# A change to a kernel

A Trainium2 kernel in Tile. Each change is traced through the code before it is run; then its result is given, and at the end why.

## The inputs

From the reference program:

~~~python
D_MODEL = 1024
BATCH = 1
SEQ = 2048
DEPTH = 1
ATT_HEADS = 8
ATT_KV_HEADS = 2
ATT_HEAD_DIM = 128
ATT_GROUP = ATT_HEADS // ATT_KV_HEADS
ROPE_THETA = 500000.0
ROPE_FRACTION = 4
IDX_HEADS = 4
IDX_DIM = 64
TOPK_MAX = 256
Q_BLOCK = 128
SSM_EXPAND = 2
SSM_D_INNER = SSM_EXPAND * D_MODEL
SSM_HEAD_DIM = 64
SSM_HEADS = SSM_D_INNER // SSM_HEAD_DIM
SSM_GROUPS = 4
SSM_STATE = 128
SSM_CONV = 4
SSM_CHUNK = 128
N_BRANCHES = 2
EPS = 1e-6
ATT_Q_DIM = ATT_HEADS * ATT_HEAD_DIM
ATT_KV_DIM = ATT_KV_HEADS * ATT_HEAD_DIM
ATT_ROT_DIM = ATT_HEAD_DIM // ROPE_FRACTION
IDX_ROT_DIM = IDX_DIM // ROPE_FRACTION
SSM_CONV_DIM = SSM_D_INNER + 2 * SSM_GROUPS * SSM_STATE
IN_SPLITS = (ATT_Q_DIM, ATT_KV_DIM, ATT_KV_DIM, ATT_Q_DIM, IDX_HEADS * IDX_DIM, IDX_DIM, IDX_HEADS,
             SSM_D_INNER, SSM_CONV_DIM, SSM_HEADS, N_BRANCHES * D_MODEL)
IN_DIM = sum(IN_SPLITS)
kernel_name = "hybrid_dsa_mamba2_gated_block"
_drawn_inputs = setup_inputs
def setup_inputs(seed: int = 0) -> dict:
    key = jax.random.key(seed)
    ks = jax.random.split(key, 24)
    nrm = jax.random.normal
    f32 = jnp.float32
    dt0 = jnp.exp(jax.random.uniform(ks[14], (DEPTH, SSM_HEADS), dtype=f32)
                  * (np.log(0.1) - np.log(0.001)) + np.log(0.001))
    return {
        "x": nrm(ks[0], (BATCH, SEQ, D_MODEL), f32),
        "c": nrm(ks[1], (BATCH, D_MODEL), f32),
        "positions": jnp.broadcast_to(jnp.arange(SEQ, dtype=jnp.int32)[None, :], (BATCH, SEQ)),
        "ada_w": nrm(ks[2], (DEPTH, D_MODEL, 3 * D_MODEL), f32) * (0.5 * D_MODEL ** -0.5),
        "ada_b": nrm(ks[3], (DEPTH, 3 * D_MODEL), f32) * 0.01,
        "norm_g": 1.0 + 0.1 * nrm(ks[4], (DEPTH, D_MODEL), f32),
        "w_in": nrm(ks[5], (DEPTH, D_MODEL, IN_DIM), f32) * D_MODEL ** -0.5,
        "q_norm_g": 1.0 + 0.1 * nrm(ks[6], (DEPTH, ATT_HEAD_DIM), f32),
        "k_norm_g": 1.0 + 0.1 * nrm(ks[7], (DEPTH, ATT_HEAD_DIM), f32),
        "idx_k_ln_g": 1.0 + 0.1 * nrm(ks[8], (DEPTH, IDX_DIM), f32),
        "idx_k_ln_b": 0.01 * nrm(ks[9], (DEPTH, IDX_DIM), f32),
        "conv_w": nrm(ks[10], (DEPTH, SSM_CONV, SSM_CONV_DIM), f32) * SSM_CONV ** -0.5,
        "conv_b": 0.01 * nrm(ks[11], (DEPTH, SSM_CONV_DIM), f32),
        "dt_bias": dt0 + jnp.log(-jnp.expm1(-dt0)),
        "a_log": jnp.log(jax.random.uniform(ks[12], (DEPTH, SSM_HEADS), f32, 1.0, 16.0)),
        "d_skip": 1.0 + 0.1 * nrm(ks[13], (DEPTH, SSM_HEADS), f32),
        "ssm_norm_g": 1.0 + 0.1 * nrm(ks[15], (DEPTH, SSM_D_INNER), f32),
        "w_branch_att": nrm(ks[16], (DEPTH, ATT_Q_DIM, D_MODEL), f32) * ATT_Q_DIM ** -0.5,
        "w_branch_ssm": nrm(ks[17], (DEPTH, SSM_D_INNER, D_MODEL), f32) * SSM_D_INNER ** -0.5,
        "w_out": nrm(ks[18], (DEPTH, D_MODEL, D_MODEL), f32) * D_MODEL ** -0.5,
    }
def setup_inputs(seed=0):
    import zlib
    import numpy as np
    out = dict(_drawn_inputs(seed))
    spreads = {}
    factors = {'ada_b': 8.0,
     'q_norm_g': 8.0,
     'k_norm_g': 8.0,
     'idx_k_ln_g': 8.0,
     'idx_k_ln_b': 42.59,
     'conv_b': 8.0,
     'd_skip': 5.792,
     'ssm_norm_g': 3.251}
    for name, (base, spread) in spreads.items():
        noise = np.random.default_rng([zlib.crc32(name.encode()), seed]).standard_normal(out[name].shape)
        drawn = base * np.exp(spread * noise) if base else spread * noise
        out[name] = jnp.asarray(drawn.astype(out[name].dtype))
    for name, factor in factors.items():
        out[name] = (out[name] * factor).astype(out[name].dtype)
    return out
~~~

## The kernel

This version passes the check below. Parts that the changes do not touch are left out, as marked.

~~~python
import math
from contextlib import ExitStack
import numpy as _np
import concourse.bass as bass
import concourse.tile as tile
from concourse import mybir
import concourse._compat as _compat
def _warn_once_fixed(msg, *args, **kwargs):
    pass
_compat.warn_once_per_call_stack = _warn_once_fixed
_compat.log.warn_once_per_call_stack = _warn_once_fixed
try:
# ... lines 13 to 19 left out
U8 = mybir.dt.uint8
I8 = mybir.dt.int8
AF = mybir.ActivationFunctionType
OP = mybir.AluOpType
AX = mybir.AxisListType
PSUM = bass.MemoryType.PSUM
DRAM = bass.MemoryType.DRAM
P = 128
D = 1024
KC = D // P
HD = 128
# ... lines 31 to 35 left out
SH = 32
SG = 4
SP = 64
EPS = 1e-6
# ... lines 40 to 42 left out
C_Q, C_K, C_V, C_ZA = 0, 1024, 1280, 1536
C_QI, C_DT, C_G = 2560, 8004, 8036
C_ZS, C_X, C_B, C_C = 2884, 4932, 6980, 7492
def inv_freq(rot):
    return _np.power(_np.float32(THETA), -(_np.arange(0, rot, 2, dtype=_np.float32) / _np.float32(rot))).astype(_np.float32)
class Layer:
    def __init__(self, ctx, tc, a, out):
        self.ctx, self.tc, self.nc, self.a, self.out = ctx, tc, tc.nc, a, out
        self.S = a["x"].shape[1]
        self.HT = self.S // 2
        self.NT = self.S // P
        self.topk = min(256, self.S // 4)
        self.dram = ctx.enter_context(tc.tile_pool(name="scratch", bufs=1, space=DRAM))
        self.const = ctx.enter_context(tc.tile_pool(name="const", bufs=1))
        self.bg, self.credit, self.done, self.ps = [], 0.0, set(), {}
    def pump(self, us):
        self.credit = min(self.credit + us, 40.0)
        while self.credit > 0 and self.bg:
            try:
                r = next(self.bg[0])
                if r == 0:
                    break
                self.credit -= r
            except StopIteration:
                self.bg.pop(0)
    def drain(self):
        while self.bg:
            try:
                if next(self.bg[0]) == 0:
                    raise RuntimeError("background work waits for what never comes")
            except StopIteration:
                self.bg.pop(0)
    def banks(self, ctx, name, side="left", **bufs):
# ... lines 76 to 78 left out
    def bank(self, tag):
        pool, n = self.ps[tag]
        return pool.tile([P, 512], F32, name=tag, tag=tag, bufs=n)
    def mm3(self, ps, sh, sl, mh, ml, start, stop):
        t = self.nc.tensor
        t.matmul(ps, sh, mh, start=start, stop=False)
        t.matmul(ps, sl, mh, start=False, stop=False)
        t.matmul(ps, sh, ml, start=False, stop=stop)
    def rsqrt(self, pool, v, n, eps=EPS, scale=1.0):
        nc = self.nc
        w = pool.tile([P, n], F32, name="rs_w", tag="rs_w", bufs=2)
        i = pool.tile([P, n], I32, name="rs_i", tag="rs_i", bufs=2)
        y = pool.tile([P, n], F32, name="rs_y", tag="rs_y", bufs=3)
        s = pool.tile([P, n], F32, name="rs_s", tag="rs_s", bufs=2)
        nc.vector.tensor_scalar(w, v, scale, eps, op0=OP.mult, op1=OP.add)
        nc.vector.tensor_scalar(i, w.bitcast(I32), 1, None, op0=OP.logical_shift_right)
        nc.vector.tensor_scalar(y.bitcast(I32), i, -1.0, 1597463007.0, op0=OP.mult, op1=OP.add)
        for _ in range(3):
            nc.vector.tensor_tensor(s, y, y, op=OP.mult)
            nc.vector.scalar_tensor_tensor(s, s, -0.5, w, op0=OP.mult, op1=OP.mult)
            nc.vector.scalar_tensor_tensor(y, s, 1.5, y, op0=OP.add, op1=OP.mult)
        return y
    def consts(self):
        nc, a, c = self.nc, self.a, self.const
        self.ident = c.tile([P, P], F32, name="ident")
        nc.gpsimd.memset(self.ident, 0.0)
        nc.gpsimd.affine_select(self.ident, self.ident, pattern=[[-1, P]], compare_op=OP.not_equal,
                                fill=1.0, base=0, channel_multiplier=1)
        self.ones = c.tile([P, P], F32, name="ones")
        nc.gpsimd.memset(self.ones, 1.0)
# ... lines 109 to 121 left out
        cp = tmp.enter_context(self.tc.tile_pool(name="cols", bufs=1))
        va = cp.tile([P, P], F32, name="va")
        vb = cp.tile([P, P], F32, name="vb")
        nc.vector.memset(va, 0.0)
        nc.vector.memset(vb, 0.0)
        nc.sync.dma_start(va[0:8], a["c"].rearrange("b (k p) -> (b k) p", p=P))
        nc.sync.dma_start(va[8:16], a["norm_g"].rearrange("b (k p) -> (b k) p", p=P))
        nc.sync.dma_start(va[16:32], a["ada_b"][:, 0:2 * D].rearrange("b (k p) -> (b k) p", p=P))
        pos_i = cp.tile([self.NT, P], I32, name="pos_i")
        nc.sync.dma_start(pos_i, a["positions"].rearrange("b (t p) -> (b t) p", p=P))
        nc.vector.tensor_copy(va[32:32 + self.NT], pos_i)
# ... lines 133 to 138 stand in the diff
        self.ca = c.tile([P, P], F32, name="ca")
        self.cb = c.tile([P, P], F32, name="cb")
        nc.vector.tensor_copy(self.ca, pt[:, 0:P])
        nc.vector.tensor_copy(self.cb, pt[:, P:2 * P])
        tmp.close()
        self.sc = c.tile([P, KC], F32, name="sc")
        nc.scalar.activation(self.sc, self.ca[:, 0:8], AF.Silu)
# ... lines 146 to 153 left out
        self.dtb = bcast("dtb", a["dt_bias"], SH)
        self.neg_a = bcast("neg_a", a["a_log"], SH)
        self.dsk = bcast("dsk", a["d_skip"], SH)
    def rope_tables(self):
        nc, c, NT = self.nc, self.const, self.NT
        nf = ROPE_HALF + IDX_HALF
        with self.tc.tile_pool(name="rope", bufs=1) as p:
            inv = p.tile([P, nf], F32, name="inv")
            for i, v in enumerate(list(inv_freq(2 * ROPE_HALF)) + list(inv_freq(2 * IDX_HALF))):
                nc.gpsimd.memset(inv[:, i:i + 1], float(v))
            ang = p.tile([P, NT, nf], F32, name="ang")
            for t in range(NT):
                nc.vector.tensor_scalar(ang[:, t], inv, self.ca[:, 32 + t:33 + t], None, op0=OP.mult)
            two_pi = 2 * math.pi
            c1 = 6.28125
            c2 = float(_np.float32(_np.round((two_pi - c1) * 2 ** 18) / 2 ** 18))
            c3 = float(_np.float32(two_pi - c1 - c2))
            self.cos = c.tile([P, NT, nf], F32, name="cos")
            self.sin = c.tile([P, NT, nf], F32, name="sin")
            for tab, turn in ((self.sin, 0.0), (self.cos, 0.25)):
                n = p.tile([P, NT, nf], F32, name="n")
                r = p.tile([P, NT, nf], F32, name="r")
                ni = p.tile([P, NT, nf], I32, name="ni")
                nc.vector.tensor_scalar(n, ang, 1.0 / two_pi, turn, op0=OP.mult, op1=OP.add)
                nc.vector.tensor_copy(ni, n)
                nc.vector.tensor_copy(n, ni)
                nc.vector.scalar_tensor_tensor(r, n, -c1, ang, op0=OP.mult, op1=OP.add)
                nc.vector.scalar_tensor_tensor(r, n, -c2, r, op0=OP.mult, op1=OP.add)
                nc.vector.scalar_tensor_tensor(r, n, -c3, r, op0=OP.mult, op1=OP.add)
                if turn:
                    nc.vector.tensor_scalar(r, r, two_pi * turn, None, op0=OP.add)
                m = p.tile([P, NT, nf], F32, name="m")
                nc.vector.tensor_scalar(m, r, math.pi, -two_pi, op0=OP.is_gt, op1=OP.mult)
                nc.vector.tensor_tensor(r, r, m, op=OP.add)
                nc.vector.tensor_scalar(m, r, -math.pi, two_pi, op0=OP.is_lt, op1=OP.mult)
# ... lines 189 to 261 stand in the diff
        lo = self.wpool.tile([P, 512], F32R, name="w_lo", tag="w_lo", bufs=self.wb)
        nc.scalar.copy(hi[:, :cols], raw[:, :cols])
        self.w_eng.tensor_tensor(lo[:, :cols], raw[:, :cols], hi[:, :cols].bitcast(F32), op=OP.subtract)
        return hi, lo
    def w_tok(self, segs):
        cols = sum(n for _, n in segs)
        res = []
        for k in range(KC):
            raw = self.wpool.tile([P, 512], F32, name="w_raw", tag="w_raw", bufs=3)
            o = 0
            for c0, n in segs:
                self.nc.sync.dma_start(raw[:, o:o + n], self.a["w_in"][0, k * P:(k + 1) * P, c0:c0 + n])
                o += n
            hi, lo = self.split_w(raw, cols)
            res.append((hi[:, :cols], lo[:, :cols]))
        return res
    def w_strip(self, c0):
        res = []
        w = self.a["w_in"][0].rearrange("(k p) c -> p k c", p=P)
        for j in range(2):
            raw = self.wpool.tile([P, 512], F32, name="w_raw", tag="w_raw", bufs=3)
            self.nc.sync.dma_start(raw.rearrange("p (k c) -> p k c", k=4), w[:, 4 * j:4 * j + 4, c0:c0 + P])
            hi, lo = self.split_w(raw)
            for k in range(4):
                res.append((hi[:, k * P:(k + 1) * P], lo[:, k * P:(k + 1) * P]))
        return res
    def proj_tok(self, w, t):
        cols = w[0][0].shape[1]
        ps = self.bank("mm")
        hi, lo = self.h[t // 4]
        s = slice((t % 4) * P, (t % 4 + 1) * P)
        for k in range(KC):
            self.mm3(ps[:, :cols], hi[:, k, s], lo[:, k, s], w[k][0], w[k][1], k == 0, k == KC - 1)
        return ps
    def proj_strip(self, w, s):
        ps = self.bank("mm")
        hi, lo = self.h[s]
        for k in range(KC):
            self.mm3(ps, w[k][0], w[k][1], hi[:, k], lo[:, k], k == 0, k == KC - 1)
        return ps
    def rope(self, pool, x1, x2, t0, nt, half, heads):
        nc = self.nc
        o = 0 if half == ROPE_HALF else ROPE_HALF
        sh = [P, nt, heads, half]
        cos = self.cos[:, t0:t0 + nt, None, o:o + half].to_broadcast(sh)
        sin = self.sin[:, t0:t0 + nt, None, o:o + half].to_broadcast(sh)
        t = [pool.tile([P, nt * heads * half], F32, name=f"ro{i}", tag=f"ro{i}", bufs=1).rearrange(
            "p (t h d) -> p t h d", t=nt, h=heads) for i in range(4)]
        nc.vector.tensor_tensor(t[0], x1, cos, op=OP.mult)
        nc.vector.tensor_tensor(t[1], x2, sin, op=OP.mult)
        nc.vector.tensor_tensor(t[2], x2, cos, op=OP.mult)
# ... lines 313 to 329 stand in the diff
            qh = qs.rearrange("p t (h d) -> p t h d", d=ID)
            self.rope(p, qh[..., 0:IDX_HALF], qh[..., IDX_HALF:2 * IDX_HALF], t0, 4, IDX_HALF, IH)
            qd = self.dram.tile([4 * P, 256], F32, name=f"qi{hf}_{g}")
            nc.scalar.dma_start(qd.rearrange("(t p) c -> p t c", p=P), qs)
            for i in range(4):
                self.qi[t0 + i] = qd[i * P:(i + 1) * P]
            kd = p.tile([P, 4, 2, ID], F32, name="kd", bufs=1)
            k = kd[:, :, 0]
            mu = p.tile([P, 4], F32, name="mu", bufs=2)
            var = p.tile([P, 4], F32, name="var", bufs=2)
            nc.vector.tensor_reduce(mu, e[:, :, 256:320], axis=AX.X, op=OP.add)
            nc.vector.tensor_scalar(mu, mu, 1.0 / ID, None, op0=OP.mult)
            nc.vector.tensor_tensor(k, e[:, :, 256:320], mu[:, :, None].to_broadcast([P, 4, ID]), op=OP.subtract)
            sq = kd[:, :, 1]
            nc.vector.tensor_tensor(sq, k, k, op=OP.mult)
            nc.vector.tensor_reduce(var, sq, axis=AX.X, op=OP.add)
            r = self.rsqrt(p, var, 4, scale=1.0 / ID)
            nc.vector.tensor_tensor(k, k, r[:, :, None].to_broadcast([P, 4, ID]), op=OP.mult)
            nc.vector.tensor_tensor(k, k, self.lng[:, None, :].to_broadcast([P, 4, ID]), op=OP.mult)
            nc.vector.tensor_tensor(k, k, self.lnb[:, None, :].to_broadcast([P, 4, ID]), op=OP.add)
            kh = kd[:, :, 0:1]
            self.rope(p, kh[..., 0:IDX_HALF], kh[..., IDX_HALF:2 * IDX_HALF], t0, 4, IDX_HALF, 1)
            nc.vector.tensor_copy(kd[:, :, 1], k)
            ps = self.bank("tr")
            for i in range(4):
                nc.tensor.transpose(ps[:, i * P:(i + 1) * P], kd[:, i].rearrange("p a d -> p (a d)"), self.ident)
            cs = slice(t0 * P, (t0 + 4) * P)
            h = p.tile([P, 512], F32R, name="kih", bufs=1)
            nc.scalar.copy(h[64:128], ps[64:128])
            nc.scalar.copy(self.kk[0:64, cs], ps[0:64])
            nc.vector.tensor_tensor(self.kk[64:128, cs], ps[64:128], h[64:128].bitcast(F32), op=OP.subtract)
    def pieces(self, n):
        res, o = [], 0
# ... lines 363 to 376 left out
        ps = self.bank("tr")
# ... lines 378 to 382 left out
        nc.vector.tensor_tensor(ql, ps, qh.bitcast(F32), op=OP.subtract)
# ... lines 384 to 399 left out
    def scores_of(self, blocks, tag):
        buf = self.spool.tile([P, 2048], F32, name="score" + tag, bufs=1)
        sc, o = [], 0
# ... lines 403 to 409 left out
    def count(self, sc, thr, op, cnt):
        for i, x in enumerate(sc):
            n = x.shape[1]
            junk = self.spool.tile([P, 2048], U8, name="junk", bufs=1)
            t = thr if isinstance(thr, float) else thr[:, i:i + 1]
            self.nc.vector.tensor_scalar(junk[:, :n], x, t, 0.0, op0=op, op1=OP.add, accum_out=cnt[:, i:i + 1])
    def search_exact(self, sc):
        nc, nb, k = self.nc, len(sc), float(self.topk)
        T, cand, acc = (self.small(nb, I32, n) for n in ("T", "cand", "accept"))
# ... lines 419 to 429 left out
    def search_sign(self, sc):
        nc, nb, k = self.nc, len(sc), float(self.topk)
        T, cand, acc = (self.small(nb, I32, n) for n in ("sT", "scand", "saccept"))
# ... lines 433 to 436 left out
        def signs(thr):
            for i, x in enumerate(sc):
                n = x.shape[1]
                junk = self.spool.tile([P, 2048], I8, name="sjunk", bufs=1)
                nc.scalar.activation(junk[:, :n], x, AF.Sign, scale=-1.0, bias=thr[:, i:i + 1],
                                     accum_out=sg[:, i:i + 1])
        nc.vector.memset(T, 0)
        signs(T.bitcast(F32))
        nc.vector.tensor_tensor(acc, sg, lim, op=OP.is_le)
        nc.vector.tensor_scalar(T, acc, 1.0, None, op0=OP.subtract)
# ... lines 447 to 453 left out
        one, lo, hi, c = (self.small(nb, I32, n) for n in ("s_one", "s_lo", "s_hi", "s_c"))
        nc.vector.tensor_scalar(one, T, 0.0, None, op0=OP.is_ge)
        nc.vector.tensor_scalar(one, one, 2.0, -1.0, op0=OP.mult, op1=OP.add)
        nc.vector.tensor_scalar(lo, T, 0xFFFF, None, op0=OP.bitwise_and)
        nc.vector.tensor_scalar(hi, T, 16, 0xFFFF, op0=OP.logical_shift_right, op1=OP.bitwise_and)
        nc.vector.tensor_tensor(lo, lo, one, op=OP.add)
        nc.vector.tensor_scalar(c, lo, 65535.5, None, op0=OP.is_ge)
        nc.vector.tensor_tensor(hi, hi, c, op=OP.add)
        nc.vector.tensor_scalar(c, lo, 0.0, None, op0=OP.is_lt)
        nc.vector.tensor_tensor(hi, hi, c, op=OP.subtract)
        nc.vector.tensor_scalar(lo, lo, 0xFFFF, None, op0=OP.bitwise_and)
        nc.vector.tensor_scalar(hi, hi, 16, None, op0=OP.logical_shift_left)
        nc.vector.tensor_tensor(cand, hi, lo, op=OP.bitwise_or)
# ... lines 467 to 502 left out
    def select(self, bd, ba):
# ... lines 504 to 510 left out
        T = [None, None]
# ... lines 512 to 523 left out
    def qk_norm(self, src, t0, nt, heads, g):
        nc, p = self.nc, self.work
        ss = p.tile([P, nt * heads], F32, name="qss", tag="qss", bufs=2)
        xh = src.rearrange("p t (h d) -> p t h d", d=HD)
        for t in range(nt):
            for h in range(heads):
                junk = p.tile([P, HD], BF16, name="qjunk", tag="qjunk", bufs=1)
# ... lines 531 to 537 left out
    def kv(self, hf):
        nc, p = self.nc, self.work
        nt = self.HT // P
        w = self.w_tok([(C_K, 512)])
        for t in range(0, nt, 2):
# ... lines 543 to 554 left out
            for h in range(2):
                pt = self.bank("tr")
                for i in range(2):
                    nc.tensor.transpose(pt[:, i * P:(i + 1) * P], ke[:, i, h * HD:(h + 1) * HD], self.ident)
                kh = p.tile([P, 256], F32R, name="kh", bufs=1)
                kl = p.tile([P, 256], F32R, name="kl", bufs=1)
                nc.scalar.copy(kh, pt[:, :256])
                nc.vector.tensor_tensor(kl, pt[:, :256], kh.bitcast(F32), op=OP.subtract)
                nc.scalar.dma_start(self.k_hi[hf][h, :, t * P:(t + 2) * P], kh.bitcast(F32))
                nc.scalar.dma_start(self.k_lo[hf][h, :, t * P:(t + 2) * P], kl.bitcast(F32))
            self.pump(10.0 * self.rate - 4.5)
    def queries(self, hf):
        nc, p = self.nc, self.work
        nt = self.HT // P
        for c in range(2):
            w = self.w_tok([(C_Q + 512 * c, 512)])
            for t in range(0, nt, 2):
                qe = p.tile([P, 2, 512], F32, name="qe", bufs=2)
                for i in range(2):
                    ps = self.proj_tok(w, t + i)
                    nc.scalar.copy(qe[:, i], ps)
# ... lines 576 to 578 left out
                self.pump(10.4 * self.rate - 4.0)
    def z_ssm(self, hf):
        nc, p = self.nc, self.work
        nt = self.HT // P
        for c in range(4):
            w = self.w_tok([(C_ZS + 512 * c, 512)])
            for t in range(nt):
                ps = self.proj_tok(w, t)
                e = p.tile([P, 512], F32, name="ev", tag="ev", bufs=2)
# ... lines 588 to 640 stand in the diff
        m = nt * SH
        with self.tc.tile_pool(name=f"dts{hf}", bufs=1, side="right") as p:
            x = self.dt[hf].rearrange("p t h -> p (t h)")
            u = p.tile([P, m], F32, name="u")
            z = p.tile([P, m], F32, name="z")
            z2 = p.tile([P, m], F32, name="z2")
            nc.scalar.activation(u, x, AF.Abs)
            nc.scalar.activation(u, u, AF.Exp, scale=-1.0)
# ... lines 649 to 661 left out
            adt = p.tile([P, nt, SH], F32, name="adt")
            nc.vector.tensor_tensor(adt, self.dt[hf], self.neg_a[:, None, :].to_broadcast([P, nt, SH]), op=OP.mult)
            adt = adt.rearrange("p t h -> p (t h)")
            ps = self.bank("bg")
            nc.tensor.matmul(ps[:, :m], self.tri, adt, start=True, stop=True)
            ac = c.tile([P, nt, SH], F32, name="acum", tag="acum", bufs=1)
            acf = ac.rearrange("p t h -> p (t h)")
            nc.vector.tensor_copy(acf, ps[:, :m])
            ps = self.bank("bg")
            nc.tensor.matmul(ps[:, :m], self.ones, adt, start=True, stop=True)
            ea = c.tile([P, nt, SH], F32, name="ea", tag="ea", bufs=1)
            cd = c.tile([P, nt, SH], F32, name="cd", tag="cd", bufs=1)
# ... lines 674 to 681 left out
            for o in range(0, m, P):
                pt = self.bank("tr")
# ... lines 684 to 687 left out
    def ssd(self, hf):
        nt = self.HT // P
        for c in range(nt):
            first = hf == 0 and c == 0
            last = hf == 1 and c == nt - 1
            ss = self.ssd_pool.tile([P, SG], F32, name="sss", bufs=2)
# ... lines 694 to 701 left out
    def ssd_group(self, hf, c, g, first, last, ss):
        nc, p = self.nc, self.ssd_pool
        ac, ea, cd, ds = self.sv[hf]
        tk = slice(c * P, (c + 1) * P)
# ... lines 706 to 713 left out
        r0 = c * SH + 8 * g
        nc.sync.dma_start(e, self.acT[hf][r0:r0 + 8].rearrange("h l -> (h l)")[None, :].to_broadcast([P, 8 * P]).rearrange(
            "p (h l) -> p h l", h=8))
        bT, cT, bt = (p.tile([P, P], F32, name=n, bufs=2) for n in ("bT", "cT", "bt"))
# ... lines 718 to 720 left out
        x = p.tile([P, 512], F32, name="sx", bufs=2)
        z = p.tile([P, 512], F32, name="sz", bufs=2)
        nc.sync.dma_start(x, self.xs[hf][tk, g * 512:(g + 1) * 512])
        nc.sync.dma_start(z, self.zs[hf][tk, g * 512:(g + 1) * 512])
        ch, cl, bh, bl = (p.tile([P, P], F32R, name=n, bufs=2) for n in ("ch", "cl", "bh", "bl"))
# ... lines 726 to 730 left out
        nc.scalar.activation(e, e, AF.Exp, scale=-1.0)
        ps = self.bank("bg")
# ... lines 733 to 770 left out
        nc.scalar.activation(z, y, AF.Square, accum_out=ss)
# ... lines 772 to 774 left out
        tk = slice(c * P, (c + 1) * P)
        nc.vector.tensor_scalar(y, y, r, None, op0=OP.mult)
        pt = self.bank("tr")
# ... lines 778 to 784 left out
        nc, HT, nt = self.nc, self.HT, self.HT // P
        p = self.apool
        res = {}
# ... lines 788 to 798 left out
        HT = self.HT
        res = [(0, o, o, m) for o, m in self.pieces(min(n, HT))]
# ... lines 801 to 805 left out
        nt = self.HT // P
        hf, t = divmod(b, nt)
        n = (b + 1) * P
        tk = slice(t * P, (t + 1) * P)
# ... lines 810 to 816 left out
        pt = self.bank("tr")
# ... lines 818 to 822 left out
        nc.vector.tensor_tensor(ql, pt, qh.bitcast(F32), op=OP.subtract)
# ... lines 824 to 851 left out
        nt = self.HT // P
# ... lines 853 to 890 left out
        u, sc, steps = start(0)
        for _ in sc:
# ... lines 893 to 909 left out
    def prep_w(self, pool, tag, bufs, src, g=None):
# ... lines 911 to 913 left out
        hi = p.tile([P, 512], F32R, name=tag + "h", tag=tag + "h", bufs=bufs)
        lo = p.tile([P, 512], F32R, name=tag + "l", tag=tag + "l", bufs=bufs)
# ... lines 916 to 930 left out
    def split_m(self, src, shape=None):
# ... lines 932 to 934 left out
        hi = p.tile([P, 512], F32R, name="bmh", bufs=4)
        lo = p.tile([P, 512], F32R, name="bml", bufs=4)
        nc.scalar.copy(hi, raw)
        nc.vector.tensor_tensor(lo, raw, hi.bitcast(F32), op=OP.subtract)
        return hi, lo
    def branches(self):
        nc, p = self.nc, self.tp
        sbs = self.S // 512
# ... lines 943 to 945 left out
        for mh in range(2):
            for s in range(sbs):
                hf, ls = divmod(s, sb_h)
                tk = slice(ls * 512, (ls + 1) * 512)
                mg = [None] * 4
                nxt_e, nxt_l = [], []
                for br, (nk, ws) in enumerate(((8, early), (16, late))):
                    acc = [self.bank(f"br{i}") for i in range(4)]
                    for k in range(nk):
                        h, l = self.split_m((self.oT if br == 0 else self.yT)[hf][k * P:(k + 1) * P, tk])
                        for i in range(4):
                            cs = slice(i * P, (i + 1) * P)
# ... lines 958 to 960 left out
                    for i in range(4):
                        m0 = br * D + mh * 512 + i * P
                        g = p.tile([P, 512], F32, name="bg", bufs=4)
# ... lines 964 to 967 left out
                        else:
# ... lines 969 to 971 left out
                            r0 = mh * 512 + i * P
# ... lines 973 to 975 left out
        self.ws = [early, late]
    def output(self):
        nc, p = self.nc, self.tp
        gate = p.tile([P, D], F32, name="gate")
        nc.sync.dma_start(gate, self.gate_d.to_broadcast([P, D]))
        for t in range(self.NT):
            s, i = divmod(t, 4)
            tk = slice(i * P, (i + 1) * P)
            m = [self.split_m(self.mT[s][j * 512:(j + 1) * 512, tk].rearrange("(k c) l -> c k l", c=P), 4)
                 for j in range(2)]
            for c in range(2):
                cs = slice(c * 512, (c + 1) * 512)
                x = p.tile([P, 512], F32, name="bg", bufs=4)
# ... lines 989 to 1000 left out
        while not all(k in self.done for k in keys):
            yield 0
    def phase_bg(self):
        tc = self.tc
        yield from self.wait("idx")
# ... lines 1006 to 1008 left out
        for hf, part in enumerate((rounds[:cut], rounds[cut:])):
            with tc.tile_pool(name=f"search{hf}", bufs=1, side="right") as self.spool:
                for bd, ba in part:
                    yield from self.select(bd, ba)
            yield from self.wait(f"ssm{hf}")
            self.ssd_scalars(hf)
            yield 8.0
            with tc.tile_pool(name=f"ssd{hf}", bufs=1, side="right") as self.ssd_pool:
                yield from self.ssd(hf)
        yield from self.wait("att")
# ... lines 1019 to 1023 left out
    def batches(self, blocks):
        left, res = sorted(blocks, reverse=True), []
        while left:
            g, room = [], 16
            for b in list(left):
                if b + 1 <= room:
                    g.append(b)
                    room -= b + 1
                    left.remove(b)
            res.append(g)
        return res
    def run(self):
        nc, tc, S, HT = self.nc, self.tc, self.S, self.HT
        nt = HT // P
        d = self.dram.tile
        self.qi, self.dt, self.sv = {}, {}, {}
        h2 = range(2)
        self.q = [d([HT, D], F32, name=f"q{i}") for i in h2]
        self.k_hi = [d([2, HD, HT], F32, name=f"khi{i}") for i in h2]
        self.k_lo = [d([2, HD, HT], F32, name=f"klo{i}") for i in h2]
        self.v_hi = [d([HT, 256], F32, name=f"vhi{i}") for i in h2]
        self.v_lo = [d([HT, 256], F32, name=f"vlo{i}") for i in h2]
        self.za = [d([D, HT], F32, name=f"za{i}") for i in h2]
        self.gt = [d([2 * D, HT], F32, name=f"gt{i}") for i in h2]
        self.zs = [d([HT, 2 * D], F32, name=f"zs{i}") for i in h2]
        self.xs = [d([HT, 2 * D], F32, name=f"xs{i}") for i in h2]
        self.bT = [d([512, HT], F32, name=f"bT{i}") for i in h2]
        self.cT = [d([512, HT], F32, name=f"cT{i}") for i in h2]
        self.bt = [d([HT, 512], F32, name=f"bt{i}") for i in h2]
        self.acT = [d([nt * SH, P], F32, name=f"acT{i}") for i in h2]
        self.oT = [d([D, HT], F32, name=f"oT{i}") for i in h2]
        self.yT = [d([2 * D, HT], F32, name=f"yT{i}") for i in h2]
# ... lines 1056 to 1061 stand in the diff
        kkp = self.ctx.enter_context(tc.tile_pool(name="kkp", bufs=1, side="right"))
# ... lines 1063 to 1107 stand in the diff
            self.attention()
            self.drain()
        banks.close()
        self.banks(self.ctx, "ps_end", br0=2, br1=2, br2=2, br3=2)
        self.wbp = self.ctx.enter_context(tc.tile_pool(name="wb", bufs=1))
        self.tp = self.ctx.enter_context(tc.tile_pool(name="tail", bufs=1))
        self.branches()
        self.output()
_INS = ['x', 'c', 'positions', 'ada_w', 'ada_b', 'norm_g', 'w_in', 'q_norm_g', 'k_norm_g', 'idx_k_ln_g', 'idx_k_ln_b',
# ... lines 1117 to 1121 left out
def kernel(**inputs):
    import concourse.bacc as _bacc
    from concourse.bass_utils import run_bass_kernel_spmd as _run
    nc = _bacc.Bacc("TRN2", target_bir_lowering=False, num_devices=1)
    arrays, aps = {}, {}
    for name in _INS:
        v = _np.ascontiguousarray(inputs[name])
        arrays[f"in_{name}_dram"] = v
        aps[name] = nc.dram_tensor(f"in_{name}_dram", v.shape, mybir.dt.from_np(v.dtype), kind="ExternalInput").ap()
    shape = inputs["x"].shape
    out = nc.dram_tensor("out_0_dram", shape, F32, kind="ExternalOutput").ap()
# ... lines 1133 to 1136 left out
~~~

## The check

Each version is built for the chip and then run in the instruction-level simulator with its race detector on. The run must end, and the outputs must be finite and agree with the reference within bounds. A version can fail by a data race, a semaphore race, a deadlock, NaN or inf, wrong values, a read of memory that it has not written, or a refusal by the build. The simulator fills memory that was never written with NaN and refuses most reads of bytes that still belong to an earlier tile. Tile gives a tile its slot at its first write; tiles of one tag take their slots in the order in which the code first writes them, while other ready work may be reordered; a deadlock over slots is found when the kernel is built. The race detector takes semaphore waits and drains, with what follows from them, as order. Queue order serves between TensorE's matmuls and transposes, except in the row-tile case below; on another engine it does not order a compute instruction's write after an earlier compute instruction's read, whatever the distance. It also counts as data races, when nothing orders them, two engines on one PSUM bank and 32-partition quadrant, reads included; two matmuls from different row tiles of one tiling mode into one bank and quadrant; and two Pool instructions in which different Q7 cores both read or both write the same 16 partitions, the cores being counted from each operand's start partition. A wait on an engine's compute instruction covers its earlier compute instructions. Most reads of SBUF or PSUM bytes last written under another tensor's name are refused, padding included.

## Change 1, to the kernel above

~~~diff
--- before.py
+++ after.py
@@ -133,6 +133,7 @@
         nc.sync.dma_start(va[48:64], a["ssm_norm_g"].rearrange("b (k p) -> (b k) p", p=P))
         nc.sync.dma_start(vb[0:96], a["conv_w"].rearrange("b t (k p) -> (b t k) p", p=P))
         nc.sync.dma_start(vb[96:120], a["conv_b"].rearrange("b (k p) -> (b k) p", p=P))
+        nc.sync.dma_start(vb[120:128], a["ada_b"][:, 2 * D:].rearrange("b (k p) -> (b k) p", p=P))
         pt = self.bank("mm")
         nc.tensor.transpose(pt[:, 0:P], va, self.ident)
         nc.tensor.transpose(pt[:, P:2 * P], vb, self.ident)
@@ -189,73 +190,83 @@
                 nc.vector.tensor_tensor(r, r, m, op=OP.add)
                 nc.vector.tensor_scalar(r, r, 3.1415925, -3.1415925, op0=OP.min, op1=OP.max)
                 nc.scalar.activation(tab, r, AF.Sin)
-    def modulation(self):
+    def mod_load(self, pool, part):
+        res = []
+        for k in range(KC):
+            w = pool.tile([P, D], F32, name="adaw", tag="adaw", bufs=8)
+            self.nc.sync.dma_start(w, self.a["ada_w"][0, k * P:(k + 1) * P, part * D:(part + 1) * D])
+            res.append(w)
+        return res
+    def mod_cols(self, w, ps):
+        for i in range(KC):
+            for k in range(KC):
+                self.nc.tensor.matmul(ps[:, i:i + 1], w[k][:, i * P:(i + 1) * P], self.sc[:, k:k + 1], start=k == 0,
+                                      stop=k == KC - 1)
+    def modulation(self, pool):
         nc, c = self.nc, self.const
         self.shift = c.tile([P, KC], F32, name="shift")
         self.amp = c.tile([P, KC], F32, name="amp")
-        mod = c.tile([P, 2 * KC], F32, name="mod")
-        self.gate_d = self.dram.tile([1, D], F32, name="gate_d")
-        with self.tc.tile_pool(name="ada", bufs=1) as p:
-            def piece(j):
-                acc = p.tile([P, 512], F32, name="acc", bufs=2)
-                for k in range(KC):
-                    w = p.tile([P, 512], F32, name="w", bufs=8)
-                    nc.sync.dma_start(w, self.a["ada_w"][0, k * P:(k + 1) * P, j * 512:(j + 1) * 512])
-                    if k == 0:
-                        nc.vector.tensor_scalar(acc, w, self.sc[:, 0:1], None, op0=OP.mult)
-                    else:
-                        nc.vector.scalar_tensor_tensor(acc, w, self.sc[:, k:k + 1], acc, op0=OP.mult, op1=OP.add)
-                ps = self.bank("mm")
-                nc.tensor.matmul(ps, self.ones, acc, start=True, stop=True)
-                return ps
-            for j in range(4):
-                ps = piece(j)
-                for i in range(4):
-                    scr = p.tile([P, P], F32, name="scr", bufs=2)
-                    nc.vector.scalar_tensor_tensor(scr, ps[:, i * P:(i + 1) * P], 1.0, self.ident, op0=OP.mult,
-                                                   op1=OP.mult, accum_out=mod[:, 4 * j + i:4 * j + i + 1])
-            nc.vector.tensor_tensor(mod, mod, self.ca[:, 16:32], op=OP.add)
-            nc.vector.tensor_copy(self.shift, mod[:, 0:KC])
-            nc.vector.scalar_tensor_tensor(self.amp, mod[:, KC:], 1.0, self.ca[:, 8:16], op0=OP.add, op1=OP.mult)
-            def gate():
-                gb = p.tile([1, D], F32, name="gb")
-                nc.sync.dma_start(gb, self.a["ada_b"][:, 2 * D:])
-                for j in (4, 5):
-                    ps = piece(j)
-                    s = slice((j - 4) * 512, (j - 3) * 512)
-                    nc.vector.tensor_tensor(gb[:, s], gb[:, s], ps[0:1], op=OP.add)
-                nc.sync.dma_start(self.gate_d, gb)
-            gate()
-    def norm_half(self, hf, hb=2):
-        nc = self.nc
+        for part in range(2):
+            ps = self.bank("mm")
+            self.mod_cols(self.mod_load(pool, part), ps)
+            b = self.ca[:, 16 + 8 * part:24 + 8 * part]
+            if part == 0:
+                nc.vector.tensor_tensor(self.shift, ps[:, 0:KC], b, op=OP.add)
+            else:
+                nc.vector.tensor_tensor(self.amp, ps[:, 0:KC], b, op=OP.add)
+                nc.vector.scalar_tensor_tensor(self.amp, self.amp, 1.0, self.ca[:, 8:16], op0=OP.add, op1=OP.mult)
+    def mod_gate(self, pool):
+        nc, p = self.nc, pool
+        ps = self.bank("tr")
+        self.mod_cols(self.mod_load(pool, 2), ps)
+        g = p.tile([P, P], F32, name="gcol")
+        nc.vector.memset(g, 0.0)
+        nc.vector.tensor_tensor(g[:, 0:KC], ps[:, 0:KC], self.gb, op=OP.add)
+        pt = self.bank("tr")
+        nc.tensor.transpose(pt[:, 0:P], g, self.ident)
+        nc.vector.tensor_copy(g[0:KC], pt[0:KC, 0:P])
+        nc.sync.dma_start(self.gate_d.rearrange("b (k p) -> (b k) p", p=P), g[0:KC])
+    def x_pair(self, row):
+        nc, p = self.nc, self.xpool
+        x = p.tile([P, 2, D], F32, name="x", bufs=self.xb)
+        nc.sync.dma_start(x, self.a["x"][0, row:row + 2 * P, :].rearrange("(t p) d -> p t d", p=P))
+        ss = p.tile([P, 2], F32, name="ss", bufs=2)
+        for t in range(2):
+            junk = p.tile([P, 512], F32, name="h", bufs=2)
+            nc.scalar.activation(junk.bitcast(U8)[:, 0:D], x[:, t], AF.Square, accum_out=ss[:, t:t + 1])
+        r = self.rsqrt(p, ss, 2, scale=1.0 / D)
+        for t in range(2):
+            nc.vector.tensor_scalar(x[:, t], x[:, t], r[:, t:t + 1], None, op0=OP.mult)
+        return x
+    def h_steps(self, h, x, half, tags):
+        nc, p = self.nc, self.xpool
+        hi, lo = h
+        cs = slice(half * 256, half * 256 + 256)
+        for k in range(0, KC, 2):
+            ps = self.bank(tags[(k // 2) % len(tags)])
+            for j in range(2):
+                for t in range(2):
+                    o = j * 256 + t * P
+                    nc.tensor.transpose(ps[:, o:o + P], x[:, t, (k + j) * P:(k + j + 1) * P], self.ident)
+            e = p.tile([P, 512], F32, name="h", bufs=2).rearrange("p (j l) -> p j l", j=2)
+            for j in range(2):
+                nc.scalar.activation(e[:, j], ps[:, j * 256:(j + 1) * 256], AF.Identity,
+                                     bias=self.shift[:, k + j:k + j + 1], scale=self.amp[:, k + j:k + j + 1])
+            nc.vector.tensor_copy(hi[:, k:k + 2, cs], e)
+            nc.vector.tensor_tensor(lo[:, k:k + 2, cs], e, hi[:, k:k + 2, cs].bitcast(F32), op=OP.subtract)
+            yield
+    def h_new(self):
         sbs = self.HT // 512
-        res = []
-        with self.tc.tile_pool(name="xn", bufs=1) as p:
-            for s in range(sbs):
-                hi = self.hpool.tile([P, KC, 512], F32R, name="h_hi", tag="h_hi", bufs=sbs)
-                lo = self.hpool.tile([P, KC, 512], F32R, name="h_lo", tag="h_lo", bufs=sbs)
-                ss = p.tile([P, 4], F32, name="ss", bufs=2)
-                xs = []
-                for t in range(4):
-                    x = p.tile([P, D], F32, name="x", bufs=4)
-                    r0 = hf * self.HT + s * 512 + t * P
-                    nc.sync.dma_start(x, self.a["x"][0, r0:r0 + P, :])
-                    junk = p.tile([P, D], U8, name="junk", bufs=1)
-                    nc.scalar.activation(junk, x, AF.Square, accum_out=ss[:, t:t + 1])
-                    xs.append(x)
-                r = self.rsqrt(p, ss, 4, scale=1.0 / D)
-                for t in range(4):
-                    nc.vector.tensor_scalar(xs[t], xs[t], r[:, t:t + 1], None, op0=OP.mult)
-                for k in range(KC):
-                    ps = self.bank("mm")
-                    for t in range(4):
-                        nc.tensor.transpose(ps[:, t * P:(t + 1) * P], xs[t][:, k * P:(k + 1) * P], self.ident)
-                    h = p.tile([P, 512], F32, name="h", bufs=hb)
-                    nc.scalar.activation(h, ps, AF.Identity, bias=self.shift[:, k:k + 1], scale=self.amp[:, k:k + 1])
-                    nc.vector.tensor_copy(hi[:, k], h)
-                    nc.vector.tensor_tensor(lo[:, k], h, hi[:, k].bitcast(F32), op=OP.subtract)
-                res.append((hi, lo))
-        self.h = res
+        return tuple(self.hpool.tile([P, KC, 512], F32R, name=n, tag=n, bufs=sbs) for n in ("h_hi", "h_lo"))
+    def h_gen(self, s, row, tags):
+        x = [self.x_pair(row)]
+        yield
+        h = self.h_new()
+        for half in range(2):
+            if len(x) < 2 and half == 2 - self.xb:
+                x.append(self.x_pair(row + 256))
+            yield from self.h_steps(h, x[half], half, tags)
+        self.h[s] = h
     def split_w(self, raw, cols=512):
         nc = self.nc
         hi = self.wpool.tile([P, 512], F32R, name="w_hi", tag="w_hi", bufs=self.wb)
@@ -313,17 +324,20 @@
         nc.vector.tensor_tensor(t[3], x1, sin, op=OP.mult)
         nc.vector.tensor_tensor(x1, t[0], t[1], op=OP.subtract)
         nc.vector.tensor_tensor(x2, t[2], t[3], op=OP.add)
-    def indexer_inputs(self, hf, w):
+    def indexer_inputs(self, hf, w, g, beside):
         nc, p = self.nc, self.work
         nt = self.HT // P
-        self.dt[hf] = self.const.tile([P, nt, SH], F32, name=f"dt{hf}")
-        for g in range(nt // 4):
+        if hf not in self.dt:
+            self.dt[hf] = self.const.tile([P, nt, SH], F32, name=f"dt{hf}")
+        if True:
             t0 = hf * nt + 4 * g
             e = p.tile([P, 4, 324], F32, name="ie", bufs=1)
             for i in range(4):
                 ps = self.proj_tok(w, 4 * g + i)
                 nc.scalar.copy(e[:, i], ps[:, 0:324])
                 nc.vector.tensor_tensor(self.dt[hf][:, 4 * g + i], ps[:, 324:356], self.dtb, op=OP.add)
+                for _ in range(2):
+                    next(beside, None)
             nc.vector.tensor_scalar(self.wix[:, t0:t0 + 4], e[:, :, 320:324], IH ** -0.5, None, op0=OP.mult)
             qs = e[:, :, 0:256]
             nc.vector.tensor_scalar(qs, qs, ID ** -0.5, None, op0=OP.mult)
@@ -588,53 +602,61 @@
                 nc.scalar.activation(e, ps, AF.Silu)
                 nc.scalar.dma_start(self.zs[hf][t * P:(t + 1) * P, c * 512:(c + 1) * 512], e)
                 self.pump(5.2 * self.rate)
-    def strips(self, hf, c0, n, func, dst):
+    def strip_jobs(self, hf, kind):
+        if kind == "xbc":
+            return [(C_X + j * P, self.xbc_unit, (hf, j)) for j in range(24)]
+        return ([(C_ZA + j * P, self.gate_unit, (hf, j, AF.Silu, self.za[hf])) for j in range(8)] +
+                [(C_G + j * P, self.gate_unit, (hf, j, AF.Sigmoid, self.gt[hf])) for j in range(16)])
+    def strips(self, jobs):
+        for c0, unit, args in jobs:
+            w = self.w_strip(c0)
+            for s in range(self.HT // 512):
+                unit(self.proj_strip(w, s), s, *args)
+    def strip_block(self, jobs, ws, s, beside=iter(())):
+        for (_, unit, args), w in zip(jobs, ws):
+            unit(self.proj_strip(w, s), s, *args)
+            for _ in range(-(-10 // len(jobs))):
+                next(beside, None)
+        for _ in beside:
+            pass
+    def gate_unit(self, ps, s, hf, j, func, dst):
         nc, p = self.nc, self.work
-        for j in range(n):
-            w = self.w_strip(c0 + j * P)
-            for s in range(self.HT // 512):
-                ps = self.proj_strip(w, s)
-                e = p.tile([P, 512], F32, name="ev", tag="ev", bufs=2)
-                nc.scalar.activation(e, ps, func)
-                nc.scalar.dma_start(dst[j * P:(j + 1) * P, s * 512:(s + 1) * 512], e)
-                self.pump(5.2 * self.rate)
-    def xbc(self, hf):
+        e = p.tile([P, 512], F32, name="ev", tag="ev", bufs=2)
+        nc.scalar.activation(e, ps, func)
+        nc.scalar.dma_start(dst[j * P:(j + 1) * P, s * 512:(s + 1) * 512], e)
+        self.pump(5.2 * self.rate)
+    def xbc_unit(self, ps, s, hf, j):
         nc, p = self.nc, self.work
         sbs = self.HT // 512
-        for j in range(24):
-            w = self.w_strip(C_X + j * P)
-            for s in range(sbs):
-                ps = self.proj_strip(w, s)
-                xr = p.tile([P, 515], F32, name="xr", bufs=2)
-                halo = self.halo[:, j]
-                if hf == 0 and s == 0:
-                    nc.vector.memset(xr[:, 0:3], 0.0)
-                else:
-                    nc.vector.tensor_copy(xr[:, 0:3], halo)
-                nc.scalar.copy(xr[:, 3:515], ps)
-                if not (hf == 1 and s == sbs - 1):
-                    nc.vector.tensor_copy(halo, xr[:, 512:515])
-                y = p.tile([P, 512], F32, name="cv", bufs=2)
-                nc.vector.tensor_scalar(y, xr[:, 0:512], self.cb[:, j:j + 1], self.cb[:, 96 + j:97 + j], op0=OP.mult,
-                                        op1=OP.add)
-                for k in range(1, 4):
-                    nc.vector.scalar_tensor_tensor(y, xr[:, k:k + 512], self.cb[:, 24 * k + j:24 * k + j + 1], y,
-                                                   op0=OP.mult, op1=OP.add)
-                nc.scalar.activation(y, y, AF.Silu)
-                tk = slice(s * 512, (s + 1) * 512)
-                if j >= 16:
-                    d, jj = (self.bT[hf], j - 16) if j < 20 else (self.cT[hf], j - 20)
-                    nc.scalar.dma_start(d[jj * P:(jj + 1) * P, tk], y)
-                if j < 20:
-                    pt = self.bank("tr")
-                    for i in range(4):
-                        nc.tensor.transpose(pt[:, i * P:(i + 1) * P], y[:, i * P:(i + 1) * P], self.ident)
-                    e = p.tile([P, 512], F32, name="ev", tag="ev", bufs=2)
-                    nc.scalar.copy(e, pt)
-                    d, jj = (self.xs[hf], j) if j < 16 else (self.bt[hf], j - 16)
-                    nc.scalar.dma_start(d[tk, jj * P:(jj + 1) * P].rearrange("(t p) c -> p t c", p=P),
-                                        e.rearrange("p (t c) -> p t c", t=4))
-                self.pump(5.6 * self.rate - 2.3)
+        xr = p.tile([P, 515], F32, name="xr", bufs=2)
+        halo = self.halo[:, j]
+        if hf == 0 and s == 0:
+            nc.vector.memset(xr[:, 0:3], 0.0)
+        else:
+            nc.vector.tensor_copy(xr[:, 0:3], halo)
+        nc.scalar.copy(xr[:, 3:515], ps)
+        if not (hf == 1 and s == sbs - 1):
+            nc.vector.tensor_copy(halo, xr[:, 512:515])
+        y = p.tile([P, 512], F32, name="cv", bufs=2)
+        nc.vector.tensor_scalar(y, xr[:, 0:512], self.cb[:, j:j + 1], self.cb[:, 96 + j:97 + j], op0=OP.mult, op1=OP.add)
+        for k in range(1, 4):
+            nc.vector.scalar_tensor_tensor(y, xr[:, k:k + 512], self.cb[:, 24 * k + j:24 * k + j + 1], y, op0=OP.mult,
+                                           op1=OP.add)
+        nc.scalar.activation(y, y, AF.Silu)
+        tk = slice(s * 512, (s + 1) * 512)
+        if j >= 16:
+            d, jj = (self.bT[hf], j - 16) if j < 20 else (self.cT[hf], j - 20)
+            nc.scalar.dma_start(d[jj * P:(jj + 1) * P, tk], y)
+        if j < 20:
+            pt = self.bank("tr")
+            for i in range(4):
+                nc.tensor.transpose(pt[:, i * P:(i + 1) * P], y[:, i * P:(i + 1) * P], self.ident)
+            e = p.tile([P, 512], F32, name="ev", tag="ev", bufs=2)
+            nc.scalar.copy(e, pt)
+            d, jj = (self.xs[hf], j) if j < 16 else (self.bt[hf], j - 16)
+            nc.scalar.dma_start(d[tk, jj * P:(jj + 1) * P].rearrange("(t p) c -> p t c", p=P),
+                                e.rearrange("p (t c) -> p t c", t=4))
+        self.pump(5.6 * self.rate - 2.3)
     def ssd_scalars(self, hf):
         nc, c = self.nc, self.const
         nt = self.HT // P
@@ -1056,6 +1078,7 @@
         self.mT = [d([D, 512], F32, name=f"mT{i}") for i in range(S // 512)]
         self.mask = {b: d([P, (b + 1) * P], BF16, name=f"mask{b}") for b in range(self.NT) if (b + 1) * P > self.topk}
         self.rate = 0.85
+        self.turn = 2
         banks = ExitStack()
         self.banks(banks, "ps_bg", side="right", tr=2, bg=4)
         self.outer = self.ctx
@@ -1063,45 +1086,67 @@
         with ExitStack() as st:
             self.banks(st, "ps_mm", mm=2)
             self.consts()
-            self.rope_tables()
             self.wix = self.const.tile([P, self.NT, IH], F32, name="wix")
             self.halo = self.const.tile([P, 24, 3], F32, name="halo")
             self.state = self.const.tile([P, SG, 512], F32, name="state")
-            self.modulation()
+            self.gb = self.const.tile([P, KC], F32, name="gb")
+            nc.vector.tensor_copy(self.gb, self.cb[:, 120:128])
+            self.gate_d = self.dram.tile([1, D], F32, name="gate_d")
+            self.h = [None] * (HT // 512)
             self.hpool = st.enter_context(tc.tile_pool(name="hpool", bufs=1))
             self.wpool = st.enter_context(tc.tile_pool(name="wpool", bufs=1))
-            self.wb = 9
+            self.wb = 8
             self.w_eng = nc.gpsimd
             self.bg.append(self.phase_bg())
             self.kk = kkp.tile([P, S], F32R, name="kk")
-            with tc.tile_pool(name="idx", bufs=1) as self.work:
+            with tc.tile_pool(name="idx", bufs=1) as self.work, tc.tile_pool(name="xn", bufs=1) as self.xpool, \
+                    tc.tile_pool(name="ada", bufs=1, side="right") as ada:
+                self.xb = 2
+                blocks = [(hf, s) for hf in (1, 0) for s in range(HT // 512)]
+                gens = [self.h_gen(s, hf * HT + s * 512, ("tr", "bg")) for hf, s in blocks]
+                next(gens[0])
+                self.modulation(ada)
                 w = self.w_tok([(C_QI, 324), (C_DT, 32)])
-                for hf in (1, 0):
-                    self.norm_half(hf)
-                    self.indexer_inputs(hf, w)
+                self.rope_tables()
+                for _ in gens[0]:
+                    pass
+                for i, (hf, s) in enumerate(blocks):
+                    nxt = gens[i + 1] if i + 1 < len(blocks) else iter(())
+                    self.indexer_inputs(hf, w, s, nxt)
+                    for _ in nxt:
+                        pass
+                self.mod_gate(ada)
             self.done.add("idx")
             def qkv(hf):
                 with tc.tile_pool(name=f"qkv{hf}", bufs=1) as self.work:
                     self.kv(hf)
                     self.queries(hf)
-            def ssm_inputs(hf):
-                with tc.tile_pool(name=f"xbc{hf}", bufs=1) as self.work:
-                    self.xbc(hf)
-                    self.done.add(f"xbc{hf}")
-                    self.z_ssm(hf)
-                    self.done.add(f"ssm{hf}")
-            def gates(hf):
-                with tc.tile_pool(name=f"strips{hf}", bufs=1) as self.work:
-                    self.strips(hf, C_ZA, 8, AF.Silu, self.za[hf])
-                    self.strips(hf, C_G, 16, AF.Sigmoid, self.gt[hf])
             qkv(0)
-            ssm_inputs(0)
-            gates(0)
-            self.norm_half(1, hb=1)
-            ssm_inputs(1)
+            with tc.tile_pool(name="strips0", bufs=1) as self.work:
+                self.strips(self.strip_jobs(0, "xbc"))
+                self.z_ssm(0)
+                self.done.add("ssm0")
+                left, right = self.strip_jobs(0, "gate"), self.strip_jobs(1, "xbc")
+                n = self.turn
+                self.strips(left[:-n])
+                with tc.tile_pool(name="xn1", bufs=1) as self.xpool:
+                    self.xb = 1
+                    gens = [self.h_gen(i, HT + i * 512, ("tr",)) for i in range(2)]
+                    next(gens[0])
+                    wl, left = [self.w_strip(j[0]) for j in left[-n:]], left[-n:]
+                    self.strip_block(left, wl, 0)
+                    self.strip_block(left, wl, 1, gens[0])
+                    next(gens[1])
+                    wr = [self.w_strip(j[0]) for j in right[:n]]
+                    self.strip_block(right[:n], wr, 0, gens[1])
+                self.strip_block(right[:n], wr, 1)
+                self.strips(right[n:])
+                self.z_ssm(1)
+                self.done.add("ssm1")
             qkv(1)
             self.w_eng = nc.vector
-            gates(1)
+            with tc.tile_pool(name="strips1", bufs=1) as self.work:
+                self.strips(self.strip_jobs(1, "gate"))
         with ExitStack() as st:
             self.banks(st, "ps_att", ao=2)
             self.apool = st.enter_context(tc.tile_pool(name="att", bufs=1))
~~~

### Trace

1. Hunks in order.
 - `consts`: one more DMA, into `vb[120:128]`.
 - `modulation`, `norm_half`: replaced by `mod_load`/`mod_cols`/`modulation`/`mod_gate` (tag `adaw`, 8 slots; banks `mm`, `tr`; `gcol`) and by `x_pair`/`h_steps`/`h_gen` (tags `x`, `h`, `ss`, `h_hi`, `h_lo`; banks `tr`, `bg`).
 - `indexer_inputs`: one block `g` per call, with a generator `beside`.
 - `strips`, `xbc`: become job lists with `strip_block`, `gate_unit`, `xbc_unit`.
 - `run`: new pools `idx`, `xn`, `ada` (right), `strips0`, `xn1`, `strips1`; `wb` 9 to 8; `turn` = 2; `gb`; keys `xbc0`, `xbc1` no longer added.

2. `vb`. It is memset whole, then rows 0:96, 96:120 and now 120:128 are loaded. `ada_b[:, 2*D:]` has 1024 values, eight rows of 128. The transpose gives `cb[:, 120:128]`, column k holding gate bias k*128+p. The conv code reads columns up to 24*3+23 = 95 and 96+23 = 119, so nothing collides. `nc.vector.tensor_copy(self.gb, self.cb[:, 120:128])` follows `consts()`. Written before read.

3. `mod_cols`. `matmul(ps[:, i:i+1], w[k][:, i*P:(i+1)*P], self.sc[:, k:k+1])` has K=128 input channels, M=128 outputs, N=1; column i holds outputs i*128..+127. Does `start` for i=1 spoil column 0? The Trainium skill (PSUM page) says `first_mm` clears bits over the whole bank, not data. Group 0 has ended at k=7 and nothing adds to it again; column 1 then has its bit set by its own first matmul. Groups run one after another, i = 0, 1, ..., 7, so none is open beside another. Closed.

4. Modulation values. Part 0: `shift = ps + ca[:, 16:24]`; part 1: `amp = ps + ca[:, 24:32]`, then `(amp+1)*ca[:, 8:16]`. The old code gave the same from `mod` and `ca[:, 16:32]`. VectorE reads one PSUM input each time, which is legal. `adaw`: part 0 fills 8 slots; part 1's w[0] waits for the part 0 matmul i=7, k=0, earlier in the code. The last part waits on part 1 likewise. No cycle.

5. `mod_gate`. `g` is memset, columns 0:8 get gate plus bias, and the transpose puts chunk k on row k. `tensor_copy(g[0:KC], pt[0:KC, 0:P])` overwrites rows the transpose read, but it reads that transpose's result, so it waits for it. The DMA writes eight rows of 128 to `gate_d` as `(k p)`, the flat order that `output` broadcasts. Right.

6. `x_pair` and `h_steps`. `x` is [128, 2, 1024]; token row+t*128+p sits at `x[p, t]`. For k=0: o = 0, 128 (j=0) and 256, 384 (j=1); `e[:, j]` takes columns j*256..+255, scaled by `amp[:, k+j]`, and goes to `hi[:, k:k+2, cs]`. Half 1 uses cs 256:512 and row+256. k=2, 4 and 6 repeat it. All eight chunks and 512 tokens are written. `junk.bitcast(U8)[:, 0:D]` is 1024 of 2048 bytes in an `h` slot; it is only written, and each `e` is wholly written before it is read. No stale read.

7. Index loop by hand. Blocks are (1,0), (1,1), (0,0), (0,1). `next(gens[0])` only makes the first x pair; `modulation(ada)` then sets `shift` and `amp`; the rest of gens[0] runs, with `half == 2 - self.xb` equal to 0, so pair two takes x slot two. gens[0] fills h slot 0. Block (1,0) reads `self.h[0]` while gens[1] fills slot 1. Each indexer call takes 8 of the 9 yields, and `for _ in nxt` drains the rest, setting `self.h[1]`.
 Block (1,1) reads `h[1]` while gens[2] needs slot 0: its readers, `proj_tok` of block (1,0), are all earlier. Block (0,0) frees nothing needed late: gens[3] takes slot 1, read last by (1,1). The end state is half 0 in both, as `qkv(0)` needs. `dt[hf]` is made once per half by `if hf not in self.dt`.

8. Is `wb` 8 enough? `w_tok` holds 8 hi and 8 lo tiles through the whole phase, and no other weight tile is made until `kv`. At the turn, `wl` is 2 strips of 2 tiles = 4, and `wr` 4 more: 8. Earlier strips precede both and release them. No wait runs backwards.

9. The turn. `next(gens[0])` fills the single x slot. `strip_block(left, wl, 0)` is the last reader of the old `h[0]`; then `strip_block(left, wl, 1, gens[0])` reads the old `h[1]` while gens[0] takes the freed slot 0. With `xb = 1`, pair two is made at half 1, after half 0's transposes, so its slot wait is met. gens[0] is drained, `h[0]` is new; gens[1] then takes old `h[1]`'s slot while `wr` runs on s=0. Only after the drain does `strip_block(right[:n], wr, 1)` read `h[1]`. The tuple `wl, left = ..., left[-n:]` evaluates its right side first. Jobs 22 and 23 of the gates are done for s=0 and 1; xbc jobs 0 and 1 likewise, and 2..23 by `strips(right[n:])`.

10. Halo. For hf=1 the order becomes j=0 s0, j=1 s0, j=0 s1, j=1 s1. `halo = self.halo[:, j]` is per strip; hf 0 s=1 wrote it, s0 of hf 1 reads then rewrites it. Order per j is unchanged.

11. Background keys. The printed waits are `idx`, `ssm{hf}` and `att`. `ssm0` and `ssm1` are still added, each after its xbc and z strips. Some generator lines are left out; `xbc` keys used to be set before `ssm`, so a wait after `ssm` would have no need of them. No printed line waits on `xbc`.

12. Banks. `mm` 2, `tr` 2, `bg` 4 make eight. `bg` is used by `h_steps` only in the index phase, where `phase_bg` has not begun. In the turn only `tr` is used, each taken and released within a step, as `xbc_unit` does.

13. Space in the index phase, bytes per partition. hpool 4*16384 = 65536; wpool 16*2048+3*2048 = 38912; idx 5184+2048+2048+2048+416 = 11744; xn 16384+4096+352 = 20832; ada 32768+512 = 33280; rope 96+5*1536 = 7776; kk 8192; const from printed names about 22560 (state 8192, acum/ea/cd and one more 4096, cos/sin 3072, dt 2048, the rest small). Sum 208832, against about 208 KiB (about 212,800): about 4,000 left. Lines 109 to 121 are left out and can hold a few 512-byte masks; seven would still fit. With `wb` 9 another 4096 would leave nothing, so the cut is what makes room.

14. Space at the turn. strips0 about 12.3 KiB (ev, xr, cv) plus xn1 about 12.6 KiB replaces the old 19.3 KiB of `xn`; less 4 KiB of weights, growth is about 1.6 KiB. The right-hand `search` and `ssd` pools are partly left out, so the total cannot be formed.

15. Weighing. Values, slot order and banks all close. The riskiest new access is the reuse of h slots while projections still read: it closes with `strip_block(left, wl, 0)` coming before gens[0] writes, and with `self.h[s] = h` set only after the last step. What stays open is space, in the index phase by a few KiB and at the turn by an unseen total. The forecast is a pass, with a refusal for space the chief alternative.

Verdict before the run: it passes the check (chance of passing: 82 in 100).

### Result

The version passed the check.

## Why change 1 passed

A near version deadlocked:

~~~text
DeadlockException: Deadlock detected!
Tile x_11497 (needed by I-11498, InstDMACopy from kernel.py::232) is waiting for a slot of tag 'x' (without tag= or offset=, a tile's tag is its name) of pool 'xn1' (bufs=1); all of that tag's slots are held by x_11218.
Tile tr_11542 (needed by I-11543, InstMatmult from kernel.py::250) is waiting for a slot of tag 'tr' (without tag= or offset=, a tile's tag is its name) of pool 'ps_bg' (bufs=2); all of that tag's slots are held by tr_11522, tr_11532.
[cut]
~~~

From that version to this one:

~~~diff
--- before.py
+++ after.py
@@ -264,5 +264,5 @@
         h = self.h_new()
         for half in range(2):
-            if half == 0:
+            if len(x) < 2 and half == 2 - self.xb:
                 x.append(self.x_pair(row + 256))
             yield from self.h_steps(h, x[half], half, tags)
~~~

The easiest place to break is the turn, where `xn1` runs with `self.xb = 1`, so tag `x` has one slot. `if len(x) < 2 and half == 2 - self.xb:` makes the second `x_pair` at half 1. By then the code has already issued all the half 0 transposes that read the first pair, so its slot can be freed. With `xb = 2` the same test gives half 0, and the second pair takes the other slot.

The near version's `if half == 0:` asks for pair two before half 0's `h_steps`. Its message fits: x_11497, needed by a DMA, waits for tag `x` of `xn1` (bufs=1), held by x_11218, whose transposes come later in the code.

The stuck `tr` tile is likely the same cycle. Pair two's `junk` uses tag `h`, which must be first written in code order, and it waits for the x load. The later `e` tiles of half 0 then get no slot, so tr_11522 and tr_11532 are not evacuated and the next transpose has no bank. The printed part of the message, which is cut, does not name the `h` link.

The deciding rule is the stated first-write order within a tag, together with the code's slot counts.

On a chip. No chip run of this version is shown, and a pass in the simulator leaves that open.

The trace in hindsight. The forecast was right. Step 9 decided it: "With `xb = 1`, pair two is made at half 1, after half 0's transposes". Step 15 ranked reuse of the h slots as riskiest; the near run broke at the `x` slot, which step 9 had closed.

Step 1 calls all six pools of `run` new, but `idx`, `xn`, `ada` and `strips{hf}` stood in the code before; only `xn1` is a new name.

Three figures of step 14 are false. "about 12.3 KiB" for strips0 is 12352 bytes, 12.06 KiB. "about 12.6 KiB" for xn1 is 12640 bytes, 12.34 KiB. "growth is about 1.6 KiB" is 12352 + 12640 - 19808 - 4096 = 1088 bytes, 1.06 KiB.

The const figure in step 13 and the unseen waits in step 11 rested partly on left-out lines. The build and run settle the open doubts over space and keys for this version.

To carry over. When a generator is reused with fewer slots for a tag, check for each slot count that every reader of the old tile is issued before the code first writes the next one, or can run without waiting for that write, including through any other tag that both share.
